# A change to a kernel

A Trainium2 kernel in raw Bass. Each change is traced through the code before it is run; then its result is given, and at the end why.

## The inputs

From the reference program:

~~~python
D_MODEL = 1024
BATCH = 1
SEQ = 512
DEPTH = 1
DEC_BATCH = 8
DEC_SEQ = 4
PAST_LEN = 4096
PAGE_SIZE = 128
N_HEADS_M = 4
HEAD_DIM_M = 256
D_MLSTM = N_HEADS_M * HEAD_DIM_M
MLSTM_CHUNK = 64
POOL_WINDOWS = (2, 4, 8, 16)
N_POOL_GROUPS = 4
POOL_GROUP_DIM = 128
D_POOL = N_POOL_GROUPS * POOL_GROUP_DIM
POOL_BUF = 15
N_EXPERTS = 16
N_EXPERT_GROUPS = 4
EXPERTS_PER_GROUP = N_EXPERTS // N_EXPERT_GROUPS
TOP_K = 2
D_EXPERT = 512
N_IN = 4 * D_MLSTM + 2 * N_HEADS_M + D_POOL + 2 * D_MODEL
ALPHA = (2 * DEPTH) ** 0.25
BETA = (8 * DEPTH) ** -0.25
LN_EPS = 1e-5
kernel_name = "xlstm_pool_moe_hybrid_step"
_drawn_inputs = setup_inputs
def setup_inputs(seed: int = 0) -> dict:
    key = jax.random.key(seed)
    ks = jax.random.split(key, 24)
    nrm = jax.random.normal
    H, dh = N_HEADS_M, HEAD_DIM_M
    forget_bias = jnp.linspace(3.0, 6.0, H)[None, :] + 0.1 * nrm(ks[7], (DEPTH, H))
    input_bias = 0.1 * nrm(ks[8], (DEPTH, H))
    return {
        "x_prompt": nrm(ks[0], (BATCH, SEQ, D_MODEL), jnp.float32),
        "x_sample": nrm(ks[1], (DEC_BATCH, DEC_SEQ, D_MODEL), jnp.float32),
        "state_C": nrm(ks[2], (DEPTH, DEC_BATCH, H, dh, dh), jnp.float32) * dh ** -0.5,
        "state_n": 0.5 * nrm(ks[3], (DEPTH, DEC_BATCH, H, dh), jnp.float32),
        "state_m": 0.5 * nrm(ks[4], (DEPTH, DEC_BATCH, H), jnp.float32),
        "state_pool": nrm(ks[5], (DEPTH, DEC_BATCH, POOL_BUF, D_POOL), jnp.float32),
        "w_in": nrm(ks[6], (DEPTH, D_MODEL, N_IN), jnp.float32) * D_MODEL ** -0.5,
        "b_gate": jnp.concatenate([input_bias, forget_bias], axis=-1).astype(jnp.float32),
        "hn_gain": 1.0 + 0.02 * nrm(ks[9], (DEPTH, H, dh), jnp.float32),
        "w_pool": nrm(ks[10], (DEPTH, N_POOL_GROUPS, POOL_GROUP_DIM, POOL_GROUP_DIM), jnp.float32) * POOL_GROUP_DIM ** -0.5,
        "pool_scale": 1.0 + 0.1 * nrm(ks[11], (DEPTH, D_POOL), jnp.float32),
        "w_proj_a": nrm(ks[12], (DEPTH, D_MLSTM, D_MODEL), jnp.float32) * D_MLSTM ** -0.5,
        "w_proj_b": nrm(ks[13], (DEPTH, D_POOL, D_MODEL), jnp.float32) * D_POOL ** -0.5,
        "w_out": nrm(ks[14], (DEPTH, D_MODEL, D_MODEL), jnp.float32) * (BETA * D_MODEL ** -0.5),
        "ln1_g": 1.0 + 0.02 * nrm(ks[15], (DEPTH, D_MODEL), jnp.float32),
        "ln1_b": 0.02 * nrm(ks[16], (DEPTH, D_MODEL), jnp.float32),
        "ln2_g": 1.0 + 0.02 * nrm(ks[17], (DEPTH, D_MODEL), jnp.float32),
        "ln2_b": 0.02 * nrm(ks[18], (DEPTH, D_MODEL), jnp.float32),
        "w_router": nrm(ks[19], (D_MODEL, N_EXPERTS), jnp.float32) * D_MODEL ** -0.5,
        "b_router": 0.01 * nrm(ks[20], (N_EXPERTS,), jnp.float32),
        "w_e_gate": nrm(ks[21], (DEPTH, N_EXPERTS, D_MODEL, D_EXPERT), jnp.float32) * D_MODEL ** -0.5,
        "w_e_up": nrm(ks[22], (DEPTH, N_EXPERTS, D_MODEL, D_EXPERT), jnp.float32) * D_MODEL ** -0.5,
        "w_e_down": nrm(ks[23], (DEPTH, N_EXPERTS, D_EXPERT, D_MODEL), jnp.float32) * (BETA * D_EXPERT ** -0.5),
    }
def setup_inputs(seed=0):
    import zlib
    import numpy as np
    out = dict(_drawn_inputs(seed))
    spreads = {}
    factors = {}
    for name, (base, spread) in spreads.items():
        noise = np.random.default_rng([zlib.crc32(name.encode()), seed]).standard_normal(out[name].shape)
        drawn = base * np.exp(spread * noise) if base else spread * noise
        out[name] = __import__('jax').numpy.asarray(drawn.astype(out[name].dtype))
    for name, factor in factors.items():
        out[name] = (out[name] * factor).astype(out[name].dtype)
    return out
~~~

## The kernel

This version passes the check below. Parts that the changes do not touch are left out, as marked.

~~~python
from contextlib import ExitStack
import concourse.bass as bass
from concourse import mybir
ALU = mybir.AluOpType
ACT = mybir.ActivationFunctionType
F32 = mybir.dt.float32
F32R = mybir.dt.float32r
BF16 = mybir.dt.bfloat16
I32 = mybir.dt.int32
U32 = mybir.dt.uint32
AX = mybir.AxisListType
P = 128
DM = 1024
SEQ, DB, DT = 512, 8, 4
NS = DB * DT
N = SEQ + NS
PT = SEQ // P
NT = PT + 1
HALF = N // 2
H, DH = 4, 256
NG, GD, BUF = 4, 128, 15
NE, EG, DE = 16, 4, 512
KT = DM // P
VW = DH + 2
ALPHA = 2.0 ** 0.25
# ... lines 26 to 28 left out
XTRA = 8
ROWS = [P] * PT + [NS]
CONST = {}
def _const_columns():
    at = 0
# ... lines 34 to 40 left out
C_O, C_U, C_O3, C_GA0, C_PB, C_PA0, C_MIX, C_WO, C_MOE = 12, 15, 17, 18, 20, 22, 23, 32, 36
RAW_SLOTS, SPLIT_SLOTS, MOE_SLOTS, EXPERT_SLOTS = 3, 3, 6, 4
CHUNK = 2048
def _wide_order():
    order = [("X", i) for i in range(NT)] + [("G",)]
# ... lines 46 to 48 left out
    for h in range(H):
        if h:
            order += [("S", h - 1, 0), ("S", h - 1, 1)]
        order += head(h + 1) if h < H - 1 else [("O", c) for c in range(6)]
# ... lines 53 to 65 stand in the diff
        self.sem, self.base, self.count, self.per, self.turn = sem, 0, 0, 0, 0
    def value(self):
        return self.turn * self.per + (self.base + self.count) if self.per else self.base + self.count
    def mark(self, ins):
        ins.then_inc(self.sem, 1)
# ... lines 71 to 73 left out
        self.base, self.count, self.per, self.turn = self.base + self.count, 0, per, turn
    def end(self, turns):
        assert self.count == self.per, (self.count, self.per)
        self.base, self.count, self.per, self.turn = self.base + self.per * turns, 0, 0, 0
def build(nc, consts, x_prompt, x_sample, state_C, state_n, state_m, state_pool, w_in, b_gate, hn_gain, w_pool,
# ... lines 79 to 83 left out
    def sem(name):
        sems[name] = ctx.enter_context(nc.semaphore(name))
        return sems[name]
# ... lines 87 to 92 left out
    def place(name, shape, dt, offset):
        return nc.alloc_sbuf_tensor_at(name, shape, dt, offset=offset)
    def size(shape, dt=F32):
        n = WIDTH[dt]
        for s in shape[1:]:
            n *= s
        return (n + 31) // 32 * 32
    def keep(name, shape, dt=F32):
        t = place(name, shape, dt, cursor[0])
        cursor[0] += size(shape, dt)
        return t
# ... lines 104 to 107 left out
    def lay(start, end, *items):
        out = []
        for name, shape, dt in items:
            out.append(place(name, shape, dt, start))
            start += size(shape, dt)
        assert start <= end, (items[-1][0], start - end)
        return out
    cst = keep("cst", [P, CW])
    def const(name, rows=P):
        a, w = CONST[name]
        return cst[0:rows, a:a + w]
# ... lines 119 to 126 left out
    pscale = keep("pscale", [P, NG])
    nn = keep("nn", [NS, DH])
    ntr = keep("ntr", [P, 2, DB, H])
    ch = [keep("ch0", [P, 32]), keep("ch1", [P, 32])]
    ncols = keep("ncols", [P, 72])
    nrows = keep("nrows", [72, P])
    held = keep("held", [1, 1])
    rsx = keep("rsx", [P, 1])
    den = keep("den", [P, 2, NT])
    hst = keep("hst", [P, NT, 6])
    hmv = keep("hmv", [P, NT, 2])
    hve = keep("hve", [P, NT])
    hrs = keep("hrs", [P, NT])
    hnm = keep("hnm", [P, NT])
    brt = keep("brt", [P, NE])
    wr = keep("wr", [P, KT, NE])
# ... lines 143 to 146 left out
    at_raw = cursor[0]
    raw = keep("raw", [P, RAW_SLOTS, CHUNK])
    XW = KT * N + 96
# ... lines 150 to 152 left out
    end = cursor[0]
    assert end <= limit, (end - limit)
    r_moe = r1 + 31744
    XT_END, HT_END = r_xt + 2 * XW * 4, r1
# ... lines 157 to 187 left out
    (mxl,) = lay(r_pool, r_mx, ("mxl", [P, XW], F32R))
    (mxh,) = lay(r_mx, end, ("mxh", [P, XW], F32R))
    x1, lng, lnb = lay(r_xt, XT_END, ("x1", [P, NT, DM], F32), ("lng", [P, DM], F32), ("lnb", [P, DM], F32))
    after_ln = r_xt + NT * DM * 4 + 2 * DM * 4
# ... lines 192 to 203 stand in the diff
        ("ctl", [P, XTRA + 1], I32))
    xg0, xg1, xgh0, xgh1, xgl0, xgl1, gs, hs, ys0, ys1, oh2 = lay(
# ... lines 206 to 211 stand in the diff
    def expert_slot(n):
        s = n % EXPERT_SLOTS
        return (split_hi[:, s, :], split_lo[:, s, :]) if s < SPLIT_SLOTS else (last_hi[:], last_lo[:])
    ya, ybk = lay(r_moe, end, ("ya", [P, NT, DM], F32), ("ybk", [P, NT, DM], F32))
    psum = ctx.enter_context(nc.psum_tensor("psum", [P, 8, 512], F32))
    def wide(j):
        return psum[:, 2 * (j % 2):2 * (j % 2) + 2, :]
    def narrow(j):
        return psum[:, 4 + j % 2, :]
# ... lines 221 to 224 left out
    id_in, cst_in, par_in, gate_in, wg_in, nn_in, spn_in, wp_in, x1in, ln_in, wr_in = (
        sem(n) for n in (
            "id_in", "cst_in", "par_in", "gate_in", "wg_in", "nn_in", "spn_in", "wp_in", "x1in", "ln_in", "wr_in"))
    x_in = [sem(f"x_in{i}") for i in range(NT)]
    raw_in = [sem(f"raw_in{i}") for i in range(RAW_SLOTS)]
    raw2_in = [sem(f"raw2_in{i}") for i in range(MOE_SLOTS)]
    c_in, c_out, cp_out, outs, m_out, n_out, pool_out = (
        sem(n) for n in ("c_in", "c_out", "cp_out", "outs", "m_out", "n_out", "pool_out"))
    w_hi, w_lo = sem("w_hi"), sem("w_lo")
    z_done, t_done, h_done = sem("z_done"), sem("t_done"), sem("h_done")
    z_free = [sem("z_free0"), sem("z_free1")]
    t_free = [sem("t_free0"), sem("t_free1")]
    h_free = [sem("h_free0"), sem("h_free1")]
    x_hi_ok, wgh_ok, wgl_ok, wgz_ok = (sem(n) for n in ("x_hi_ok", "wgh_ok", "wgl_ok", "wgz_ok"))
    dve, act, pool = sem("dve_step"), sem("act_step"), sem("pool_step")
    gate_m, gate_l, row_ok, em_ok, rows_dve = (
        sem(n) for n in ("gate_m", "gate_l", "row_ok", "em_ok", "rows_dve"))
    ready = sem("ready")
    diag_ok, e_ok, n_ok, qm_ok, var_ok, rstd_ok, hn_ok, c_upd, cp_ok, = (
        sem(n) for n in ("diag_ok", "e_ok", "n_ok", "qm_ok", "var_ok", "rstd_ok", "hn_ok", "c_upd", "cp_ok",
                         ))
    pt_ok, po_ok, pbh_ok, hg_ok, gh_ok, gl_ok, = (
        sem(n) for n in ("pt_ok", "po_ok", "pbh_ok", "hg_ok", "gh_ok",
# ... lines 248 to 257 stand in the diff
    g_in = [sem("g_in0"), sem("g_in1")]
    ys_out = [sem("ys_out0"), sem("ys_out1")]
    oh2_ok, ix2_done, ix2_ok, held_ok = (sem(n) for n in ("oh2_ok", "ix2_done", "ix2_ok", "held_ok"))
    yg_in = [sem(f"yg_in{i}") for i in range(NT)]
    xal_ok, dve_tail = sem("xal_ok"), sem("dve_tail")
    fin_ok, v2_ok, r2_ok, c2_ok, n2_ok, g2_ok = (sem(n) for n in ("fin_ok", "v2_ok", "r2_ok", "c2_ok", "n2_ok", "g2_ok"))
    def z_room(eng, j):
        if j >= 2:
            eng.wait_ge(z_free[j % 2], j // 2)
    def z_evacuated(eng, j):
        eng.wait_ge(z_free[j % 2], j // 2 + 1)
    def t_room(eng, j):
        if j >= 2:
            eng.wait_ge(t_free[j % 2], j // 2)
    def t_evacuated(eng, j):
        eng.wait_ge(t_free[j % 2], j // 2 + 1)
# ... lines 274 to 278 left out
    def chunk_end(c):
        if c < C_O:
            return Z[(("Q", c // 3, 1), ("K", c // 3, 1), ("W", c // 3))[c % 3]]
        if c < C_U:
            return Z["O", 2 * (c - C_O) + 1]
        if c < C_O3:
            return Z["U", 2 * (c - C_U) + 1]
        if c == C_O3:
            return Z["O", 7]
        if c < C_PB:
            return Z["M", 0, 2 * (c - C_GA0) + 1]
        if c < C_PA0:
            return Z["PB", 4 * (c - C_PB) + 3]
# ... lines 292 to 303 stand in the diff
        nc.vector.tensor_tensor(split_lo[:, slot, :], raw[:, c % RAW_SLOTS, :], split_hi[:, slot, :].bitcast(F32),
                                ALU.subtract).then_inc(w_lo, 1)
    def product3(out, a_hi, a_lo, b_hi, b_lo, first, last):
        nc.tensor.matmul(out, a_lo, b_hi, start=first, stop=False)
        nc.tensor.matmul(out, a_hi, b_lo, start=False, stop=False)
        return nc.tensor.matmul(out, a_hi, b_hi, start=False, stop=last)
    o_gate = [sga, sgb, sga, sgb, sga, sgb, sg0, sg1]
    def xcols(t, k, a, n):
        return t[:, k * N + a:k * N + a + n]
    whole = lambda c: slice(c * P, (c + 1) * P)
    PB_AT = [0, 512, 896, 1152]
    block = ctx.enter_context(nc.Block())
    @block.sync
    def _(sp):
        def load_chunk(c, src, k=KT):
# ... lines 319 to 325 left out
        def load_state(h):
            for dt in range(2):
                src = state_C[0][:, h, dt * P:(dt + 1) * P, :].rearrange("b p e -> p b e")
# ... lines 329 to 407 left out
        def expert_chunk(slot, n_wait, wt, e, half):
            if n_wait is not None:
                sp.wait_ge(w_lo, n_wait)
            if wt is w_e_down:
                dst = raw2[:, slot, :].rearrange("p (k n) -> p k n", k=2)
                src = wt[0][bass.ds(e, 1)].rearrange("o (p k) n -> p (o k) n", p=P)[:, 2 * half:2 * half + 2, :]
            else:
                dst = raw2[:, slot, :].rearrange("p (k n) -> p k n", k=4)
                src = wt[0][bass.ds(e, 1)].rearrange("o (p k) n -> p (o k) n", p=P)[:, 4 * half:4 * half + 4, :]
# ... lines 417 to 423 left out
        def store_rows():
            for i in range(NT):
                sp.wait_ge(x1_ok, i + 1)
                r = ROWS[i]
# ... lines 428 to 434 stand in the diff
            for j, (wt, half) in enumerate(((w_e_up, 0), (w_e_up, 1), (w_e_down, 0), (w_e_down, 1),
                                            (w_e_gate, 0), (w_e_gate, 1))):
                n = 6 + j
# ... lines 438 to 443 left out
        sp.wait_ge(xa_ok, 1)
# ... lines 445 to 464 left out
    def _(pl):
        minus_half = const("half")
# ... lines 467 to 480 left out
        for b in range(0, XTRA, 4):
            pl.dma_start(y_slots[(NE + b) * P:(NE + b + 4) * P, :].rearrange("(b p) d -> p b d", p=P),
                         x_hi[:, 0:4 * DM].bitcast(F32).rearrange("p (b d) -> p b d", b=4)).then_inc(y_out, 16)
        for h in range(H):
            pl.wait_ge(var_ok, h + 1)
            nc.gpsimd.tensor_tensor(hrs[:], hve[:], minus_half, ALU.pow).then_inc(rstd_ok, 1)
        for t in range(4):
            for c in range(2):
# ... lines 489 to 506 stand in the diff
        def gather(e):
            idx = bass.IndirectOffsetOnAxis(ap=idx_i[:, e:e + 1].bitcast(U32), axis=0)
            pl.indirect_dma_start(xg[e % 2][:], None, x1_rows, idx).then_inc(g_in[e % 2], 16)
# ... lines 510 to 512 left out
        pl.wait_ge(idx_ok, 1)
        pl.wait_ge(x1_out, 16 * NT)
        gather(0)
# ... lines 516 to 521 stand in the diff
                store_y(e - 4)
        for e in range(NE - 4, NE):
            store_y(e)
# ... lines 525 to 556 left out
    def _(ac):
# ... lines 558 to 714 left out
        for t in range(1, 4):
# ... lines 716 to 719 left out
            dense_split_hi(ac, c)
            mix_sig(t, 2)
            mix_sig(t, 3)
# ... lines 723 to 753 stand in the diff
            nc.scalar.mul(x1[0:r, i, :], x1[0:r, i, :], ALPHA).then_inc(xal_ok, 1)
        def split_x(e):
            nc.scalar.copy(xgh[e % 2][:], wide(0).rearrange("p b (q t) -> p (b q) t", q=4)).then_inc(xgh_ok, 1)
        def split_h():
            nc.scalar.copy(hth[:], psum[:, 6, :].rearrange("p (q t) -> p q t", q=4)).then_inc(hth_ok, 1)
        def gate_sigmoid():
            nc.scalar.activation(gs[:], psum[:, 2, :], ACT.Sigmoid).then_inc(sig_ok, 1)
        def store_rows_out(e):
            nc.scalar.copy(ys[e % 2][:].rearrange("p (b n) -> p b n", b=2), psum[:, 4:6, :]).then_inc(ya_ok, 1)
# ... lines 763 to 774 left out
        def turn(e, odd, last=False, y_used=None):
            n0 = 10 if odd else 16
            more = 16 * e - (16 if odd else 32)
            for j in range(6):
                if j == 1:
                    ac.wait_ge(w_used, 6 * e)
                    ac.wait_ge(hs_ok, e)
                    gate_sigmoid()
                if j == 4 and not last:
                    ac.wait_ge(xt_done, e + 2)
                    split_x(0 if odd else 1)
                if j < 4 or not last:
                    expert_hi(n0 - 2 + j, w_used, 6 * e + (j - 1), more)
            ac.wait_ge(w_used, 6 * e + 4)
            if y_used is not None:
                ac.wait_ge(*y_used)
            store_rows_out(0 if odd else 1)
            ac.wait_ge(hi_done, e + 1)
            split_h()
# ... lines 794 to 823 left out
    def _(ve_):
        v = nc.vector
        st = Steps(dve)
        def step(ins):
            ve_.wait_ge(dve, st.mark(ins))
        def bc(ap, axis, shape):
            return ap.unsqueeze(axis).to_broadcast(shape)
# ... lines 831 to 1113 left out
        def mix(t):
# ... lines 1115 to 1123 left out
            for c in range(2):
                ve_.wait_ge(mxh_ok, 2 * t + c + 1)
                at = slice((2 * t + c) * N, (2 * t + c + 1) * N)
                v.tensor_tensor(mxl[:, at], sg[c][:], mxh[:, at].bitcast(F32), ALU.subtract).then_inc(mxl_ok, 1)
        mix(0)
        dense_split_lo(ve_, C_MIX + 2)
        for t in range(1, 4):
            dense_split_lo(ve_, C_MIX + 3 * t)
# ... lines 1132 to 1158 stand in the diff
                last = v.bn_stats(lst[0:r, i, q, :], x1[0:r, i, 512 * q:512 * q + 512])
            step(last)
            step(v.bn_aggr(hmv[0:r, i, :], lst[0:r, i].rearrange("p q s -> p (q s)")))
            v.tensor_scalar(hve[0:r, i:i + 1], hmv[0:r, i, 1:2], EPS, None, ALU.add).then_inc(var_sem, 1)
        def row_shift(i, rstd_sem, out_sem):
            r = ROWS[i]
            ve_.wait_ge(rstd_sem, i + 1)
            v.scalar_tensor_tensor(hnm[0:r, i:i + 1], hmv[0:r, i, 0:1], -1.0, hrs[0:r, i:i + 1], ALU.mult, ALU.mult
                                   ).then_inc(out_sem, 1)
        def row_bias(i, in_sem, out_sem):
# ... lines 1169 to 1187 stand in the diff
        v.tensor_tensor(lg[0:NS, PT, :], logits[0:NS, PT, :], brt[0:NS, :], ALU.add).then_inc(t_free[T_LOGIT % 2], 1)
        t_evacuated(ve_, T_LOGIT)
        mx = rsm[:, 0, 0:NT]
# ... lines 1191 to 1199 stand in the diff
            step(v.memset(out[:, :, 0:1], 0.0))
            for k in range(1, 4):
                v.tensor_tensor(tmp[:, :, 0:k + 1], val[:, :, k:k + 1].to_broadcast([P, groups, k + 1]),
# ... lines 1203 to 1212 left out
        gsc, grk, gtm = (rsm[:, q, :] for q in (1, 2, 3))
        step(v.tensor_reduce(gsc, by4(tmp_r), AX.X, ALU.add))
        g4 = lambda t: t.rearrange("p (i g) -> p i g", g=EG)
# ... lines 1216 to 1269 stand in the diff
        def silu(done):
            ve_.wait_ge(sig_ok, done + 1)
            ve_.wait_ge(dve, st.mark(v.tensor_tensor(gs[:], psum[:, 2, :], gs[:], ALU.mult)))
        def times_up():
            v.tensor_tensor(hs[:], psum[:, 3, :], gs[:], ALU.mult).then_inc(hs_ok, 1)
        def h_low():
            v.tensor_tensor(htl[:], psum[:, 6, :].rearrange("p (q t) -> p q t", q=4), hth[:].bitcast(F32),
                            ALU.subtract).then_inc(htl_ok, 1)
# ... lines 1278 to 1284 left out
        ve_.wait_ge(w_used, 4)
        times_up()
        ve_.wait_ge(xgh_ok, 2)
# ... lines 1288 to 1293 stand in the diff
                if j == 4:
                    ve_.wait_ge(w_used, 6 * e + 2)
                    times_up()
                    if not last:
                        ve_.wait_ge(xgh_ok, e + 2)
                        x_low(0 if odd else 1)
                if j < 4 or not last:
                    moe_split_lo(n0 + j, 6 * e + (C_MOE + 3 + j))
                if j == 1:
                    silu(e)
# ... lines 1304 to 1310 stand in the diff
            turn(2 * t + 2, False)
            st.end(NE // 2 - 2)
        turn(NE - 1, True, True)
# ... lines 1314 to 1318 left out
                step(v.tensor_copy(bx, const("block")[:, bass.ds(j, 1)]))
# ... lines 1320 to 1322 left out
                    last = v.tensor_tensor(oh2[:, a], bc(const("slot"), 1, [P, NT, P]), bc(dx[:, a, :], 2, [P, NT, P]),
                                           ALU.is_equal)
# ... lines 1325 to 1353 left out
        step = step2
        for i in range(NT + 2):
            if i < NT:
# ... lines 1357 to 1362 left out
                v.tensor_scalar(hve[0:r, i:i + 1], hmv[0:r, i, 1:2], EPS, None, ALU.add).then_inc(v2_ok, 1)
# ... lines 1364 to 1368 left out
    def _(pe):
        mm = nc.tensor.matmul
        ident = const("ident")
# ... lines 1372 to 1377 stand in the diff
            r, j = ROWS[i], Z["X", i]
            pe.wait_ge(x_in[i], 16)
            z_room(pe, j)
# ... lines 1381 to 1383 left out
            last.then_inc(z_done, 1)
# ... lines 1385 to 1394 left out
        def half(j, a, c, col_, rhs_hi, rhs_lo, kk=KT, ks=None):
# ... lines 1396 to 1398 left out
            for k in range(kk) if ks is None else ks:
                w_h, w_l = chunk(c, k, col_, P, kk)
# ... lines 1401 to 1407 left out
        def value_part(h, part, parts):
            pairs = [(i, k) for i in range(NT) for k in range(KT)]
            n = len(pairs) // parts
            for i, k in pairs[part * n:part * n + n]:
# ... lines 1412 to 1416 left out
                w_h, w_l = chunk(3 * h + 2, k, 0, DH)
# ... lines 1418 to 1580 left out
        for g in range(NG):
# ... lines 1582 to 1586 left out
            last.then_inc(z_done, 1)
# ... lines 1588 to 1593 left out
        pe.wait_ge(gl_ok, KT)
        for t in range(4):
            for q in range(0 if t else 4, 6):
# ... lines 1597 to 1649 stand in the diff
            for k in range(KT):
                last = nc.tensor.transpose(out[:, k, :], cols[:, k, :], ident)
            last.then_inc(xt_done, 1)
        def up(e, n, bank, half):
            hi, lo = expert_slot(n)
            for k in range(4):
                at = slice(k * DE, (k + 1) * DE)
# ... lines 1657 to 1660 left out
        def down(n, half):
            hi, lo = expert_slot(n)
            for k in range(2):
                for a in range(2):
                    at = slice(k * DM + a * 512, k * DM + a * 512 + 512)
# ... lines 1666 to 1684 left out
        def turn(e, odd, n0, next_rows, first=False):
            pe.wait_ge(xgl_ok, e + 1)
            for j in range(4):
                pe.wait_ge(w_lo, 6 * e + (C_MOE + j - 1))
                up(1 if odd else 0, n0 + j, 2 + j // 2, j % 2)
            if next_rows is not None:
                pe.wait_ge(*next_rows)
                rows_in(0 if odd else 1)
            pe.wait_ge(htl_ok, e)
            if not first:
                pe.wait_ge(ya_ok, e - 1)
            for j in range(4, 6):
                pe.wait_ge(w_lo, 6 * e + (C_MOE + j - 1))
                down(n0 + j, j - 4)
# ... lines 1699 to 1705 stand in the diff
        turn(NE - 1, True, 16, None)
        pe.wait_ge(htl_ok, NE)
        pe.wait_ge(ya_ok, NE - 1)
        for j in range(2):
            pe.wait_ge(w_lo, C_MOE + 95 + j)
# ... lines 1711 to 1779 left out
~~~

## The check

Each version is built for the chip and then run in the instruction-level simulator with its race detector on. The run must end, and the outputs must be finite and agree with the reference within bounds. A version can fail by a data race, a semaphore race, a deadlock, NaN or inf, wrong values, a read of memory that it has not written, or a refusal by the build. The simulator fills memory that was never written with NaN and refuses most reads of bytes that still belong to an earlier tile.

## Change 1, to the kernel above

~~~diff
--- before.py
+++ after.py
@@ -53,13 +53,17 @@
     order += [("U", g) for g in range(NG)] + [("S", H - 1, 0), ("S", H - 1, 1), ("O", 6), ("O", 7)]
     order += [("M", 0, q) for q in range(4)] + [("P", g) for g in range(NG)] + [("PB", c) for c in range(KT)]
     order += [("M", 0, 4), ("M", 0, 5)] + [("M", t, q) for t in range(1, 4) for q in range(6)]
-    order += [("WO", i) for i in range(8)] + [("XT", i) for i in range(NT)]
+    order += [("WO", 0), ("WO", 1)]
+    for i in range(NT):
+        order += [("T", i)] + ([("XT", i - 1)] if i else [])
+    order += [("XT", NT - 1)]
     return {unit: i for i, unit in enumerate(order)}
 Z = _wide_order()
-J_WO, J_XT = Z["WO", 0], Z["XT", 0]
-T_COL, T_SIL, T_N, T_HEAD, T_POOL, T_PREV, T_POUT, T_NOUT, T_LOGIT, T_POS, T_CNT, T_IDX = (
-    0, 1, 2, 3, 51, 52, 53, 54, 55, 56, 57, 58)
+J_WO = Z["WO", 0]
+T_COL, T_SIL, T_N, T_HEAD, T_POOL, T_PREV, T_POUT, T_NOUT, T_LOGIT, T_POS = (
+    0, 1, 2, 3, 51, 52, 53, 54, 55, 56)
 T_PER_HEAD = 12
+OH_FIRST = (0, 4, 10, NE)
 H_PER_HEAD = 18
 class Steps:
     def __init__(self, sem):
@@ -192,12 +196,13 @@
     hth, htl = lay(after_ln, XT_END, ("hth", [P, 4, P], F32R), ("htl", [P, 4, P], F32R))
     raw2 = place("raw2", [P, MOE_SLOTS, CHUNK], F32, r_ht)
     assert r_ht + MOE_SLOTS * CHUNK * 4 <= r_moe
-    x1t, onehot = lay(r_moe, end, ("x1t", [P, KT, N], F32), ("onehot", [P, NT, NE, P], BF16))
-    rt = lay(r_moe + size([P, KT, N]) + NT * NE * P * 2, end, *[(f"rt{i}", [P, NT, NE], F32) for i in range(9)])
-    lg, pr, rk, tmp_r, sel, gate, s1, pos, dest = rt
-    (rsm,) = lay(after_ln, XT_END, ("rsm", [P, 6, NT * EG], F32))
-    gates_ab, dest_f, dx, cnt_v, ovf, incl, obase, zero16, idx_f, ovx, tok_bf, dest_i, idx_i, idx_c, ctl = lay(
-        after_ln + 2 * size([P, 4, P]), XT_END, ("gates_ab", [P, 2, NT], F32), ("dest_f", [P, 2, NT], F32),
+    at_route = at_raw + 2 * CHUNK * 4
+    x1t = [place(f"x1t{i}", [P, KT, P], F32, at_route + i * DM * 4) for i in range(2)]
+    onehot, s1, selb = lay(at_route, at_route + CHUNK * 4, ("onehot", [P, NT, 6, P], BF16), ("s1", [P, NT, NE], F32),
+                           ("selb", [P, NT, NE], BF16))
+    rsm, rk, before_b, ones_b, gates_ab, dest_f, dx, cnt_v, ovf, incl, obase, zero16, idx_f, ovx, tok_bf, dest_i, idx_i, idx_c, ctl = lay(
+        after_ln + 2 * size([P, 4, P]), XT_END, ("rsm", [P, 6, NT * EG], F32), ("rk", [P, NT, NE], F32),
+        ("before_b", [P, P], BF16), ("ones_b", [P, P], BF16), ("gates_ab", [P, 2, NT], F32), ("dest_f", [P, 2, NT], F32),
         ("dx", [P, 2, NT], F32), ("cnt_v", [P, NE], F32), ("ovf", [P, NE], F32), ("incl", [P, NE], F32),
         ("obase", [P, NE], F32), ("zero16", [P, NE], F32), ("idx_f", [P, 2 * NE], F32), ("ovx", [P, XTRA, NE], F32),
         ("tok_bf", [P, NT * 2], BF16), ("dest_i", [P, 2, NT], I32), ("idx_i", [P, NE], I32), ("idx_c", [P, 1], I32),
@@ -206,6 +211,10 @@
         r_moe, end, ("xg0", [P, DM], F32), ("xg1", [P, DM], F32), ("xgh0", [P, KT, P], F32R),
         ("xgh1", [P, KT, P], F32R), ("xgl0", [P, KT, P], F32R), ("xgl1", [P, KT, P], F32R), ("gs", [P, DE], F32),
         ("hs", [P, DE], F32), ("ys0", [P, DM], F32), ("ys1", [P, DM], F32), ("oh2", [P, 2, NT, P], BF16))
+    lg, pr, tmp_r, sel, gate, pos = lay(
+        r_moe + 9 * DM * 4 + 2 * NT * P * 2, end,
+        *[(n, [P, NT, NE], F32) for n in ("lg", "pr", "tmp_r", "sel", "gate", "pos")])
+    dest = lg
     xg, xgh, xgl, ys = (xg0, xg1), (xgh0, xgh1), (xgl0, xgl1), (ys0, ys1)
     last_hi = place("last_hi", [P, CHUNK], F32R, at_raw)
     last_lo = place("last_lo", [P, CHUNK], F32R, at_raw + CHUNK * 4)
@@ -248,10 +257,10 @@
                          "gl_ok", ))
     mt2_ok, mix_ok, mxh_ok, mxl_ok = (
         sem(n) for n in ("mt2_ok", "mix_ok", "mxh_ok", "mxl_ok"))
-    lv_ok, lr_ok, lc_ok, ln_ok, lg_ok, x1_out, x1_ok = (
-        sem(n) for n in ("lv_ok", "lr_ok", "lc_ok", "ln_ok", "lg_ok", "x1_out", "x1_ok"))
-    sh_ok, se_ok, sel_ok, oh_ok, idx_ok, xa_ok = (
-        sem(n) for n in ("sh_ok", "se_ok", "sel_ok", "oh_ok", "idx_ok", "xa_ok"))
+    lv_ok, lr_ok, x1_out, x1_ok = (sem(n) for n in ("lv_ok", "lr_ok", "x1_out", "x1_ok"))
+    warm_ok = sem("warm_ok")
+    sh_ok, se_ok, sel_ok, slot_ok, oh_ok, ix_done, idx_ok, xa_ok, bf_ok = (
+        sem(n) for n in ("sh_ok", "se_ok", "sel_ok", "slot_ok", "oh_ok", "ix_done", "idx_ok", "xa_ok", "bf_ok"))
     xt_done, xgh_ok, xgl_ok, w_used, sig_ok, hs_ok, hi_done, hth_ok, htl_ok, ya_ok, y_out = (
         sem(n) for n in ("xt_done", "xgh_ok", "xgl_ok", "w_used", "sig_ok", "hs_ok", "hi_done", "hth_ok",
                          "htl_ok", "ya_ok", "y_out"))
@@ -292,12 +301,21 @@
         if c < C_WO:
             t, q = divmod(c - C_PA0 + 2, 3)
             return Z["M", t, 2 * q + 1]
-        return J_WO + 2 * (c - C_WO) + 1
+        return Z["T", NT - 1]
     def dense_split_hi(eng, c):
         eng.wait_ge(raw_in[c % RAW_SLOTS], 16 * (c // RAW_SLOTS + 1))
         if c >= SPLIT_SLOTS:
             eng.wait_ge(z_done, chunk_end(c - SPLIT_SLOTS) + 1)
         nc.scalar.copy(split_hi[:, c % SPLIT_SLOTS, :], raw[:, c % RAW_SLOTS, :]).then_inc(w_hi, 1)
+    def out_split_hi(eng):
+        eng.wait_ge(raw_in[(C_WO + 3) % RAW_SLOTS], 16 * ((C_WO + 3) // RAW_SLOTS + 1))
+        eng.wait_ge(w_lo, C_WO + 2)
+        nc.scalar.copy(last_hi[:], raw[:, (C_WO + 3) % RAW_SLOTS, :]).then_inc(w_hi, 1)
+    def out_split_lo(eng):
+        eng.wait_ge(w_hi, C_WO + 4)
+        eng.wait_ge(w_lo, C_WO + 3)
+        nc.vector.tensor_tensor(last_lo[:], raw[:, (C_WO + 3) % RAW_SLOTS, :], last_hi[:].bitcast(F32), ALU.subtract
+                                ).then_inc(w_lo, 1)
     def dense_split_lo(eng, c):
         eng.wait_ge(w_hi, c + 1)
         slot = c % SPLIT_SLOTS
@@ -428,7 +446,6 @@
                 sp.dma_start(x1_rows[i * P:i * P + r, :], x1[0:r, i, :]).then_inc(x1_out, 16)
         store_rows()
         sp.wait_ge(x1_out, 16 * NT)
-        sp.wait_ge(lc_ok, NT)
         sp.dma_start(lng[:], ln2_g[0].partition_broadcast(P)).then_inc(ln_in, 16)
         sp.dma_start(lnb[:], ln2_b[0].partition_broadcast(P)).then_inc(ln_in, 16)
         with sp.Fori(1, NE - 1) as e:
@@ -489,18 +506,11 @@
                 z_evacuated(pl, Z["M", t, 2 + c])
                 z_evacuated(pl, Z["PB", 2 * t + c])
                 nc.gpsimd.tensor_tensor(sg[2 + c][:], sg[2 + c][:], yb[:, 2 * t + c, :], ALU.mult).then_inc(mt2_ok, 1)
-        for i in range(NT + 1):
-            if i < NT:
-                r = ROWS[i]
-                pl.wait_ge(lv_ok, i + 1)
-                nc.gpsimd.tensor_tensor(hrs[0:r, i:i + 1], hve[0:r, i:i + 1], minus_half[0:r, 0:1],
-                                        ALU.pow).then_inc(lr_ok, 1)
-            if i == 1:
-                pl.wait_ge(ln_in, 32)
-            if i:
-                r = ROWS[i - 1]
-                pl.wait_ge(ln_ok, i)
-                nc.gpsimd.tensor_tensor(x1[0:r, i - 1, :], x1[0:r, i - 1, :], lng[0:r, :], ALU.mult).then_inc(lg_ok, 1)
+        for i in range(NT):
+            r = ROWS[i]
+            pl.wait_ge(lv_ok, i + 1)
+            nc.gpsimd.tensor_tensor(hrs[0:r, i:i + 1], hve[0:r, i:i + 1], minus_half[0:r, 0:1],
+                                    ALU.pow).then_inc(lr_ok, 1)
         def hold():
             nc.gpsimd.tensor_tensor(held[:], minus_half[0:1, 0:1], minus_half[0:1, 0:1], ALU.add
                                     ).then_inc(held_ok, 1)
@@ -516,6 +526,8 @@
         gather(1)
         pl.wait_ge(y_out, 32)
         for e in range(2, NE):
+            if e in OH_FIRST:
+                pl.wait_ge(idx_ok, OH_FIRST.index(e) + 1)
             pl.wait_ge(xt_done, e - 1)
             gather(e)
             if e >= 4:
@@ -723,31 +735,26 @@
             dense_split_hi(ac, c + 1)
             mix_high(t)
             dense_split_hi(ac, c + 2)
-        dense_split_hi(ac, C_WO + 3)
+        out_split_hi(ac)
         def expert_hi(n, used_sem, used, in_more=0, slot=None):
             ac.wait_ge(raw2_in[n % MOE_SLOTS], in_more + 16 * (n // MOE_SLOTS + 1))
             ac.wait_ge(used_sem, used)
             hi, _ = expert_slot(n if slot is None else slot)
             nc.scalar.copy(hi, raw2[:, n % MOE_SLOTS, :]).then_inc(w_hi, 1)
+        def evac_x1t(i):
+            r, j = ROWS[i], Z["XT", i]
+            ac.wait_ge(z_done, j + 1)
+            src = wide(j).rearrange("p b (q t) -> p (b q) t", q=4)[:, :, 0:r]
+            nc.scalar.copy(x1t[i % 2][:, :, 0:r], src).then_inc(z_free[j % 2], 1)
+        for i in range(NT - 1):
+            evac_x1t(i)
         for n in range(3):
-            expert_hi(n, z_done, chunk_end(C_MOE + n - 3) + 1)
-        expert_hi(3, w_lo, C_MOE)
-        def evac_x1t(i):
-            ac.wait_ge(z_done, J_XT + i + 1)
-            r = ROWS[i]
-            src = wide(J_XT + i).rearrange("p b (q t) -> p (b q) t", q=4)[:, :, 0:r]
-            nc.scalar.copy(x1t[:, :, i * P:i * P + r], src).then_inc(z_free[(J_XT + i) % 2], 1)
-        for i in range(NT):
-            r = ROWS[i]
-            ac.wait_ge(lc_ok, i + 1)
-            nc.scalar.activation(x1[0:r, i, :], x1[0:r, i, :], ACT.Identity, scale=hrs[0:r, i:i + 1],
-                                 bias=hnm[0:r, i:i + 1]).then_inc(ln_ok, 1)
-            if i >= 2:
-                evac_x1t(i - 2)
-        evac_x1t(NT - 2)
+            expert_hi(n, z_done, Z["T", NT - 1] + 1)
         evac_x1t(NT - 1)
         ac.wait_ge(sh_ok, 1)
         nc.scalar.activation(pr[:], lg[:], ACT.Exp).then_inc(se_ok, 1)
+        expert_hi(3, z_done, Z["T", NT - 1] + 1)
+        nc.scalar.activation(held[:], held[:], ACT.Sigmoid).then_inc(warm_ok, 1)
         ac.wait_ge(x1_out, 16 * NT)
         for i in range(NT):
             r = ROWS[i]
@@ -1132,27 +1139,22 @@
             dense_split_lo(ve_, C_MIX + 3 * t + 1)
             mix(t)
             dense_split_lo(ve_, C_MIX + 3 * t + 2)
+        out_split_lo(ve_)
         def moe_split_lo(n, hi_count):
             ve_.wait_ge(w_hi, hi_count)
             hi, lo = expert_slot(n)
             v.tensor_tensor(lo, raw2[:, n % MOE_SLOTS, :], hi.bitcast(F32), ALU.subtract).then_inc(w_lo, 1)
+        v.tensor_copy(before_b[:], const("before"))
+        v.tensor_copy(ones_b[:], const("ones"))
+        v.tensor_copy(tok_bf[:], const("tokid"))
+        v.memset(zero16[:], 0.0).then_inc(bf_ok, 1)
         ve_.wait_ge(x1in, 16 * NT)
-        for q in range(4):
-            at = slice(256 * q, 256 * q + 256)
-            j = J_WO + 2 * q
+        for a, (r, t) in enumerate(((P, slice(0, PT)), (NS, slice(PT, NT)))):
+            j = J_WO + a
             ve_.wait_ge(z_done, j + 1)
-            v.scalar_tensor_tensor(x1[:, 0:PT, at], x1[:, 0:PT, at], ALPHA,
-                                   wide(j).rearrange("p b (q n) -> p (b q) n", q=2), ALU.mult, ALU.add
+            src = wide(j).rearrange("p b (q n) -> p (b q) n", q=2)[0:r, 0:t.stop - t.start, :]
+            v.scalar_tensor_tensor(x1[0:r, t, 0:256], x1[0:r, t, 0:256], ALPHA, src, ALU.mult, ALU.add
                                    ).then_inc(z_free[j % 2], 1)
-            ve_.wait_ge(z_done, j + 2)
-            v.scalar_tensor_tensor(x1[0:NS, PT, at], x1[0:NS, PT, at], ALPHA, wide(j + 1)[0:NS, 0, 0:256], ALU.mult,
-                                   ALU.add).then_inc(z_free[(j + 1) % 2], 1)
-            if q == 0:
-                dense_split_lo(ve_, C_WO + 3)
-            elif q < 3:
-                moe_split_lo(q - 1, C_MOE + q)
-        z_evacuated(ve_, J_WO + 6)
-        z_evacuated(ve_, J_WO + 7)
         def row_stats(i, var_sem):
             r = ROWS[i]
             for q in range(2):
@@ -1169,19 +1171,24 @@
             r = ROWS[i]
             ve_.wait_ge(in_sem, i + 1)
             v.tensor_tensor(x1[0:r, i, :], x1[0:r, i, :], lnb[0:r, :], ALU.add).then_inc(out_sem, 1)
+        step(v.memset(lg[:], 0.0))
         ve_.wait_ge(ln_in, 32)
-        for i in range(NT + 2):
-            if i < NT:
-                row_stats(i, lv_ok)
-            if 1 <= i <= NT:
-                row_shift(i - 1, lr_ok, lc_ok)
-            if i >= 2:
-                row_bias(i - 2, lg_ok, x1_ok)
-        moe_split_lo(2, C_MOE + 3)
-        moe_split_lo(3, C_MOE + 4)
-        v.memset(lg[:], 0.0)
-        v.tensor_copy(tok_bf[:], const("tokid"))
-        step(v.memset(zero16[:], 0.0))
+        for i in range(NT):
+            r, j = ROWS[i], Z["T", i]
+            ve_.wait_ge(z_done, j + 1)
+            v.scalar_tensor_tensor(x1[0:r, i, 256:DM], x1[0:r, i, 256:DM], ALPHA,
+                                   wide(j).rearrange("p b n -> p (b n)")[0:r, 0:DM - 256], ALU.mult, ALU.add
+                                   ).then_inc(z_free[j % 2], 1)
+            z_evacuated(ve_, J_WO)
+            z_evacuated(ve_, J_WO + 1)
+            z_evacuated(ve_, j)
+            row_stats(i, lv_ok)
+            step(v.scalar_tensor_tensor(x1[0:r, i, :], x1[0:r, i, :], hmv[0:r, i, 0:1], lng[0:r, :], ALU.subtract,
+                                        ALU.mult))
+            ve_.wait_ge(lr_ok, i + 1)
+            v.scalar_tensor_tensor(x1[0:r, i, :], x1[0:r, i, :], hrs[0:r, i:i + 1], lnb[0:r, :], ALU.mult, ALU.add
+                                   ).then_inc(x1_ok, 1)
+        moe_split_lo(0, C_MOE + 1)
         ve_.wait_ge(t_done, T_LOGIT + 1)
         logits = narrow(T_LOGIT)[:, 0:NT * NE].rearrange("p (i e) -> p i e", i=NT)
         v.tensor_tensor(lg[:, 0:PT, :], logits[:, 0:PT, :], bc(brt[:], 1, [P, PT, NE]), ALU.add)
@@ -1191,9 +1198,6 @@
         step(v.tensor_reduce(mx, lg[:], AX.X, ALU.max))
         v.tensor_tensor(lg[:], lg[:], bc(mx, 2, [P, NT, NE]), ALU.subtract).then_inc(sh_ok, 1)
         ve_.wait_ge(se_ok, 1)
-        step(v.tensor_reduce(rsm[:, 1, 0:NT], pr[:], AX.X, ALU.add))
-        step(v.reciprocal(rsm[:, 0, 0:NT], rsm[:, 1, 0:NT]))
-        step(v.tensor_tensor(pr[:], pr[:], bc(rsm[:, 0, 0:NT], 2, [P, NT, NE]), ALU.mult))
         def rank(out, tmp, val, groups):
             step(v.tensor_tensor(out[:, :, 1:4], val[:, :, 0:1].to_broadcast([P, groups, 3]), val[:, :, 1:4],
                                  ALU.is_ge))
@@ -1216,54 +1220,67 @@
         rank(g4(grk), g4(gtm), g4(gsc), NT)
         step(v.tensor_scalar(gtm, grk, 0.5, None, ALU.is_lt))
         step(v.tensor_tensor(by4(sel), by4(sel), bc(gtm, 2, [P, NT * EG, 4]), ALU.mult))
-        v.tensor_tensor(sel[:], sel[:], bc(const("valid"), 2, [P, NT, NE]), ALU.mult).then_inc(sel_ok, 1)
+        v.tensor_tensor(selb[:], sel[:], bc(const("valid"), 2, [P, NT, NE]), ALU.mult).then_inc(sel_ok, 1)
         ve_.wait_ge(sel_ok, 1)
+        step(v.tensor_tensor(sel[:], sel[:], bc(const("valid"), 2, [P, NT, NE]), ALU.mult))
+        step(v.tensor_tensor(gate[:], pr[:], sel[:], ALU.mult))
+        step(v.tensor_reduce(rsm[:, 0, 0:NT], gate[:], AX.X, ALU.add))
         ve_.wait_ge(t_done, T_POS + 1)
+        counts = narrow(T_POS)[:, NT * NE:(NT + 1) * NE]
+        v.tensor_copy(cnt_v[:], counts)
         step(v.tensor_copy(pos[:], narrow(T_POS)[:, 0:NT * NE].rearrange("p (i e) -> p i e", i=NT)))
         step(v.scalar_tensor_tensor(tmp_r[:], pos[:], 1.0, sel[:], ALU.add, ALU.mult))
-        step(v.tensor_scalar(tmp_r[:], tmp_r[:], -1.0, None, ALU.add))
-        for i in range(NT):
-            v.tensor_tensor(onehot[:, i], bc(const("slot"), 1, [P, NE, P]), bc(tmp_r[:, i, :], 2, [P, NE, P]),
-                            ALU.is_equal).then_inc(oh_ok, 1)
-        step(v.tensor_tensor(gate[:], pr[:], sel[:], ALU.mult))
-        step(v.tensor_reduce(rsm[:, 0, 0:NT], gate[:], AX.X, ALU.add))
+        v.tensor_scalar(tmp_r[:], tmp_r[:], -1.0, None, ALU.add).then_inc(slot_ok, 1)
+        ve_.wait_ge(slot_ok, 1)
+        def slots_of(g):
+            e0, e1 = OH_FIRST[g], OH_FIRST[g + 1]
+            for i in range(NT):
+                last = v.tensor_tensor(onehot[:, i, 0:e1 - e0], bc(const("slot"), 1, [P, e1 - e0, P]),
+                                       bc(tmp_r[:, i, e0:e1], 2, [P, e1 - e0, P]), ALU.is_equal)
+            last.then_inc(oh_ok, 1)
+        slots_of(0)
         step(v.tensor_scalar(rsm[:, 0, 0:NT], rsm[:, 0, 0:NT], 1e-37, None, ALU.max))
         step(v.reciprocal(rsm[:, 4, 0:NT], rsm[:, 0, 0:NT]))
         step(v.tensor_tensor(gate[:], gate[:], bc(rsm[:, 4, 0:NT], 2, [P, NT, NE]), ALU.mult))
         step(v.tensor_scalar(s1[:], rk[:], 0.5, None, ALU.is_lt))
-        step(v.tensor_tensor(s1[:], s1[:], sel[:], ALU.mult))
-        step(v.tensor_tensor(tmp_r[:], gate[:], s1[:], ALU.mult))
-        step(v.tensor_reduce(gates_ab[:, 0, :], tmp_r[:], AX.X, ALU.add))
-        step(v.tensor_tensor(rk[:], sel[:], s1[:], ALU.subtract))
-        step(v.tensor_tensor(tmp_r[:], gate[:], rk[:], ALU.mult))
-        step(v.tensor_reduce(gates_ab[:, 1, :], tmp_r[:], AX.X, ALU.add))
-        ve_.wait_ge(t_done, T_IDX + 1)
-        step(v.tensor_copy(idx_f[:], narrow(T_IDX)[:, 0:2 * NE]))
-        pair = idx_f[:].rearrange("p (e q) -> p e q", q=2)
-        v.scalar_tensor_tensor(idx_i[:].unsqueeze(2), pair[:, :, 1:2], float(P), pair[:, :, 0:1], ALU.mult, ALU.add
-                               ).then_inc(idx_ok, 1)
-        ve_.wait_ge(t_done, T_CNT + 1)
-        step(v.tensor_copy(cnt_v[:], narrow(T_CNT)[:, 0:NE]))
-        step(v.tensor_scalar(ovf[:], cnt_v[:], float(P), None, ALU.is_gt))
-        for k in range(2, 5):
-            step(v.scalar_tensor_tensor(ovf[:], cnt_v[:], float(P * k), ovf[:], ALU.is_gt, ALU.add))
-        step(v.tensor_tensor_scan(incl[:], ovf[:], zero16[:], 0.0, ALU.add, ALU.add))
-        step(v.tensor_tensor(obase[:], incl[:], ovf[:], ALU.subtract))
-        step(v.tensor_tensor(obase[:], obase[:], const("expert"), ALU.subtract))
-        step(v.tensor_scalar(obase[:], obase[:], 15.0, None, ALU.add))
-        step(v.tensor_scalar(dest[:], pos[:], float(P), None, ALU.is_ge))
-        step(v.tensor_tensor(dest[:], dest[:], bc(obase[:], 1, [P, NT, NE]), ALU.mult))
-        step(v.tensor_tensor(dest[:], dest[:], bc(const("expert"), 1, [P, NT, NE]), ALU.add))
-        step(v.scalar_tensor_tensor(dest[:], dest[:], float(P), pos[:], ALU.mult, ALU.add))
-        for a, s_ in enumerate((s1, rk)):
-            step(v.tensor_tensor(tmp_r[:], dest[:], s_[:], ALU.mult))
-            step(v.tensor_reduce(dest_f[:, a, :], tmp_r[:], AX.X, ALU.add))
-        v.tensor_copy(dest_i[:], dest_f[:])
-        step(v.tensor_tensor(ovx[:], bc(incl[:], 1, [P, XTRA, NE]), bc(const("block"), 2, [P, XTRA, NE]), ALU.is_le))
-        step(v.tensor_reduce(cnt_v[:, 0:XTRA], ovx[:], AX.X, ALU.add))
-        step(v.tensor_scalar(cnt_v[:, 0:XTRA], cnt_v[:, 0:XTRA], float(NE - 1), None, ALU.min))
-        step(v.tensor_copy(cnt_v[:, XTRA:XTRA + 1], incl[:, NE - 1:NE]))
-        v.tensor_copy(ctl[:], cnt_v[:, 0:XTRA + 1]).then_inc(xa_ok, 1)
+        def rows_of(g):
+            e0, e1 = OH_FIRST[g], OH_FIRST[g + 1]
+            ve_.wait_ge(ix_done, g + 1)
+            step(v.tensor_copy(idx_f[:, 2 * e0:2 * e1], psum[:, 7, 2 * e0:2 * e1]))
+            pair = idx_f[:, 2 * e0:2 * e1].rearrange("p (e q) -> p e q", q=2)
+            v.scalar_tensor_tensor(idx_i[:, e0:e1].unsqueeze(2), pair[:, :, 1:2], float(P), pair[:, :, 0:1], ALU.mult,
+                                   ALU.add).then_inc(idx_ok, 1)
+        rows_of(0)
+        for n in range(1, 4):
+            moe_split_lo(n, C_MOE + n + 1)
+        def gates_and_slots():
+            choice = v.tensor_tensor
+            step(choice(s1[:], s1[:], sel[:], ALU.mult))
+            step(choice(lg[:], gate[:], s1[:], ALU.mult))
+            step(v.tensor_reduce(gates_ab[:, 0, :], lg[:], AX.X, ALU.add))
+            step(choice(rk[:], sel[:], s1[:], ALU.subtract))
+            step(choice(lg[:], gate[:], rk[:], ALU.mult))
+            step(v.tensor_reduce(gates_ab[:, 1, :], lg[:], AX.X, ALU.add))
+            step(v.tensor_scalar(ovf[:], cnt_v[:], float(P), None, ALU.is_gt))
+            for k in range(2, 5):
+                step(v.scalar_tensor_tensor(ovf[:], cnt_v[:], float(P * k), ovf[:], ALU.is_gt, ALU.add))
+            step(v.tensor_tensor_scan(incl[:], ovf[:], zero16[:], 0.0, ALU.add, ALU.add))
+            step(v.tensor_tensor(obase[:], incl[:], ovf[:], ALU.subtract))
+            step(v.tensor_tensor(obase[:], obase[:], const("expert"), ALU.subtract))
+            step(v.tensor_scalar(obase[:], obase[:], 15.0, None, ALU.add))
+            step(v.tensor_scalar(dest[:], pos[:], float(P), None, ALU.is_ge))
+            step(v.tensor_tensor(dest[:], dest[:], bc(obase[:], 1, [P, NT, NE]), ALU.mult))
+            step(v.tensor_tensor(dest[:], dest[:], bc(const("expert"), 1, [P, NT, NE]), ALU.add))
+            step(v.scalar_tensor_tensor(dest[:], dest[:], float(P), pos[:], ALU.mult, ALU.add))
+            for a, s_ in enumerate((s1, rk)):
+                step(v.tensor_tensor(gate[:], dest[:], s_[:], ALU.mult))
+                step(v.tensor_reduce(dest_f[:, a, :], gate[:], AX.X, ALU.add))
+            v.tensor_copy(dest_i[:], dest_f[:])
+            step(v.tensor_tensor(ovx[:], bc(incl[:], 1, [P, XTRA, NE]), bc(const("block"), 2, [P, XTRA, NE]), ALU.is_le))
+            step(v.tensor_reduce(cnt_v[:, 0:XTRA], ovx[:], AX.X, ALU.add))
+            step(v.tensor_scalar(cnt_v[:, 0:XTRA], cnt_v[:, 0:XTRA], float(NE - 1), None, ALU.min))
+            step(v.tensor_copy(cnt_v[:, XTRA:XTRA + 1], incl[:, NE - 1:NE]))
+            v.tensor_copy(ctl[:], cnt_v[:, 0:XTRA + 1]).then_inc(xa_ok, 1)
         def x_low(e):
             v.tensor_tensor(xgl[e % 2][:], wide(0).rearrange("p b (q t) -> p (b q) t", q=4),
                             xgh[e % 2][:].bitcast(F32), ALU.subtract).then_inc(xgl_ok, 1)
@@ -1288,6 +1305,7 @@
         x_low(1)
         ve_.wait_ge(hth_ok, 1)
         h_low()
+        slots_of(1)
         def turn(e, odd, last=False):
             n0 = 8 if odd else 14
             for j in range(6):
@@ -1304,7 +1322,11 @@
             ve_.wait_ge(hth_ok, e + 1)
             h_low()
         turn(1, True)
+        rows_of(1)
+        slots_of(2)
         turn(2, False)
+        rows_of(2)
+        gates_and_slots()
         with ve_.Fori(1, NE // 2 - 1) as t:
             st.loop(t - 1, 2)
             turn(2 * t + 1, True)
@@ -1372,6 +1394,8 @@
         def chunk(c, k, a, n, kk=KT):
             slot, w = c % SPLIT_SLOTS, CHUNK // kk
             at = slice(k * w + a, k * w + a + n)
+            if c == C_WO + 3:
+                return last_hi[:, at], last_lo[:, at]
             return split_hi[:, slot, at], split_lo[:, slot, at]
         pe.wait_ge(id_in, 16)
         for i in range(NT):
@@ -1597,53 +1621,69 @@
                 hi, lo = (g_hi, g_lo) if q >= 4 else (x_hi, x_lo)
                 project(Z["M", t, q], C_MIX + 3 * (t - 1) + q // 2, (q % 2) * P, hi, lo)
         pe.wait_ge(mxl_ok, KT)
-        for q in range(4):
-            pe.wait_ge(w_lo, C_WO + q + 1)
-            for i in range(NT):
-                j = J_WO + 2 * q + i // PT
-                if i % PT == 0:
-                    z_room(pe, j)
-                out = wide(j).rearrange("p b (q n) -> p (b q) n", q=2)[:, i % PT, :]
-                for k in range(KT):
-                    w_h, w_l = chunk(C_WO + q, k, 0, 256)
-                    last = product3(out, xcols(mxh, k, i * P, P), xcols(mxl, k, i * P, P), w_h, w_l, k == 0,
-                                    k == KT - 1)
-                if i >= PT - 1:
-                    last.then_inc(z_done, 1)
+        def out_rows(i, q, out):
+            for k in range(KT):
+                w_h, w_l = chunk(C_WO + q, k, 0, 256)
+                last = product3(out, xcols(mxh, k, i * P, P), xcols(mxl, k, i * P, P), w_h, w_l, k == 0, k == KT - 1)
+            return last
+        pe.wait_ge(w_lo, C_WO + 1)
         for i in range(NT):
-            r, j = ROWS[i], J_XT + i
+            j = J_WO + i // PT
+            if i % PT == 0:
+                z_room(pe, j)
+            last = out_rows(i, 0, wide(j).rearrange("p b (q n) -> p (b q) n", q=2)[:, i % PT, :])
+            if i >= PT - 1:
+                last.then_inc(z_done, 1)
+        def rest_of_rows(i):
+            j = Z["T", i]
+            z_room(pe, j)
+            for q in range(1, 4):
+                pe.wait_ge(w_lo, C_WO + q + 1)
+                last = out_rows(i, q, wide(j).rearrange("p b (q n) -> p (b q) n", q=2)[:, q - 1, :])
+            last.then_inc(z_done, 1)
+        def x1_columns(i):
+            r, j = ROWS[i], Z["XT", i]
             pe.wait_ge(x1_ok, i + 1)
             z_room(pe, j)
             out = wide(j).rearrange("p b (q t) -> p (b q) t", q=4)
             for k in range(KT):
                 last = nc.tensor.transpose(out[:, k, 0:r], x1[0:r, i, whole(k)], ident[0:r, 0:r])
             last.then_inc(z_done, 1)
+        def logits_in(i):
+            r = ROWS[i]
+            z_evacuated(pe, Z["XT", i])
+            for k in range(KT):
+                last = mm(narrow(T_LOGIT)[0:r, i * NE:(i + 1) * NE], x1t[i % 2][:, k, 0:r], wr[:, k, :],
+                          start=k == 0, stop=k == KT - 1)
+            return last
         pe.wait_ge(wr_in, 16)
         t_room(pe, T_LOGIT)
-        for i in range(NT):
-            r = ROWS[i]
-            z_evacuated(pe, J_XT + i)
-            for k in range(KT):
-                last = mm(narrow(T_LOGIT)[0:r, i * NE:(i + 1) * NE], x1t[:, k, i * P:i * P + r], wr[:, k, :],
-                          start=k == 0, stop=k == KT - 1)
-        last.then_inc(t_done, 1)
+        rest_of_rows(0)
+        for i in range(1, NT):
+            rest_of_rows(i)
+            if i >= 2:
+                logits_in(i - 2)
+            x1_columns(i - 1)
+        logits_in(NT - 2)
+        x1_columns(NT - 1)
+        logits_in(NT - 1).then_inc(t_done, 1)
+        pe.wait_ge(bf_ok, 1)
         pe.wait_ge(sel_ok, 1)
-        for i in range(NT):
-            out = narrow(T_POS)[:, i * NE:(i + 1) * NE]
-            for k in range(i):
-                mm(out, const("ones"), sel[:, k, :], start=k == 0, stop=False)
-            last = mm(out, const("before"), sel[:, i, :], start=i == 0, stop=True)
-        last.then_inc(t_done, 1)
-        t_evacuated(pe, T_LOGIT)
-        for i in range(NT):
-            last = mm(narrow(T_CNT)[:, 0:NE], const("ones"), sel[:, i, :], start=i == 0, stop=i == NT - 1)
-        last.then_inc(t_done, 1)
-        pe.wait_ge(oh_ok, NT)
-        for e in range(NE):
-            for i in range(NT):
-                last = mm(narrow(T_IDX)[:, 2 * e:2 * e + 2], onehot[:, i, e, :], tok_bf[:, 2 * i:2 * i + 2],
-                          start=i == 0, stop=i == NT - 1)
-        last.then_inc(t_done, 1)
+        t_room(pe, T_POS)
+        out = narrow(T_POS)
+        chosen = selb[:].rearrange("p i e -> p (i e)")
+        mm(out[:, 0:NE], before_b[:], chosen[:, 0:NE], start=True, stop=True)
+        for k in range(1, NT + 1):
+            mm(out[:, k * NE:(NT + 1) * NE], ones_b[:], chosen[:, 0:(NT + 1 - k) * NE], start=k == 1, stop=False)
+        mm(out[:, NE:NT * NE], before_b[:], chosen[:, NE:NT * NE], start=False, stop=True).then_inc(t_done, 1)
+        def rows_of(g):
+            pe.wait_ge(oh_ok, g + 1)
+            for e in range(OH_FIRST[g], OH_FIRST[g + 1]):
+                for i in range(NT):
+                    last = mm(psum[:, 7, 2 * e:2 * e + 2], onehot[:, i, e - OH_FIRST[g], :], tok_bf[:, 2 * i:2 * i + 2],
+                              start=i == 0, stop=i == NT - 1)
+            last.then_inc(ix_done, 1)
+        rows_of(0)
         def rows_in(e):
             out = wide(0).rearrange("p b (q t) -> p (b q) t", q=4)
             cols = xg[e % 2][:].rearrange("t (p k) -> t k p", k=KT)
@@ -1699,7 +1739,11 @@
             pe.wait_ge(hs_ok, e + 1)
             hidden_in()
         turn(1, True, 4, (g_in[0], 32), first=True)
-        with pe.Fori(1, NE // 2 - 1) as t:
+        rows_of(1)
+        turn(2, False, 10, (g_in[1], 32))
+        rows_of(2)
+        turn(3, True, 16, (g_in[0], 48))
+        with pe.Fori(2, NE // 2 - 1) as t:
             turn(2 * t, False, 10, (g_in[1], 16 * t + 16))
             turn(2 * t + 1, True, 16, (g_in[0], 16 * t + 32))
         turn(NE - 2, False, 10, (g_in[1], 16 * (NE // 2)))
~~~

### Trace

1. Hunks in order.
   - `_wide_order`: WO0, WO1, then T and XT interleaved. T_CNT and T_IDX go, and OH_FIRST arrives.
   - Layout: x1t becomes two tiles in raw slot 2, followed there by onehot, s1 and selb. rsm, rk, before_b and ones_b go after htl. lg, pr, tmp_r, sel, gate and pos go after oh2.
   - Semaphores: lc_ok, ln_ok and lg_ok go. slot_ok, ix_done, bf_ok and warm_ok arrive.
   - Chunk 35 is split into last_hi/last_lo.
   - SP drops its lc_ok wait. Pool drops the gain multiply and gathers in stages on idx_ok.
   - ACT evacuates XT0 to XT3 before the expert splits and runs a Sigmoid on `held`.
   - DVE gets a new layer norm, a bf16 selection, and staged slots and indices.
   - PE interleaves rows, transposes and logits, does one combined T_POS product, and puts the index products in bank 7.

2. PE order against Z. With J = J_WO: WO0=J, WO1=J+1, T0=J+2, T1=J+3, XT0=J+4, T2=J+5, XT1=J+6, T3=J+7, XT2=J+8, T4=J+9, XT3=J+10, XT4=J+11. PE issues rest(0); rest(1), XT0; rest(2), logits(0), XT1; rest(3), logits(1), XT2; rest(4), logits(2), XT3; logits(3), XT4, logits(4). The orders agree.

3. Can DVE and ACT, both incrementing z_free, confuse a wait? Each `z_room` of j needs the evacuation of j-2 in the same parity. T2 (J+5) waits for T1, and XT3 (J+10) waits for XT2. One increment is outstanding per parity, so the counts are unambiguous.

4. Does ACT's new order deadlock? evac 0 to 3 need XT0 to XT3. These need x1_ok 1 to 4 and DVE, and DVE needs T results, lr_ok and ln_in. DVE then waits w_hi 37 from `expert_hi(0)`, which waits for T4. T4 is already done by XT3. XT4 needs T4 evacuated, which DVE did. No cycle.

5. Chunk 35 uses raw slot 35%3=2. last_hi lies over raw slot 0 (chunk 33) and last_lo over raw slot 1 (chunk 34). `out_split_hi` waits w_lo 34, so chunk 33 is consumed. `out_split_lo` waits w_lo 35, so chunk 34 is consumed. PE waits w_lo 36 at q=3 and selects last_hi/last_lo for that chunk. Expert slot 3 overwrites last_hi only after Z T4.

6. x1t over raw slot 2: evac 0 follows XT0, whose PE stream already waited w_lo 36, so the raw reads are over. evac 2 reuses x1t[0]: its z_done XT2 comes after logits(0) and logits(1) in PE order, and the Trainium skill's tensor page says matmuls complete in program order. evac 3 follows logits(2). evac 4 follows logits(3). The reuse closes.

7. onehot is 5*6*128*2 = 7680 bytes, s1 320, selb 160: 8160 of 8192. They overlap x1t. DVE writes selb only after T_LOGIT is done, so every x1t read has ended.

8. Region after htl: offset 32768 of 35584 leaves 2816. The items are 480+320+256+256+192+320+128+512+32+64+64+32+64 = 2720 bytes. It fits.

9. before_b and tok_bf lie over x_lo's tail. Is PE still reading x_lo? `dense_split_lo(34)` waits w_hi 35, and that hi split waits chunk_end(31) = Z[M,3,5], the last M product. Those reads are finished before the copies.

10. New pools against the expert buffers: xg, xgh, xgl, gs, hs and ys come to nine 4096-byte units, and oh2 takes 2560. lg starts exactly at +39424, so gathers and turns cannot overwrite tmp_r, pos or sel.

11. `step(v.memset(lg[:], 0.0))` now runs while PE still reads mxh and mxl for T0 to T4. Does lg at r_moe+39424 touch mxh at r_mx? The lines that set r_mx and r_pool are left out. If mxl began at r_moe and mxh followed it directly, the pair would end at +35584, below lg. The question stays a risk with no printed proof.

12. T_POS product. The first matmul writes columns 0:16 with start. k=1 starts 16:96, clearing bits but leaving data, and columns 0:16 are complete. k=2..5 add onto narrower tails. Column i receives chosen 0..i-1, and block 5 receives all five: the count. The last product adds `before` on 16:80. One start is followed by adds on written columns, so the values are right. 0/1 in BF16 is exact, and sums are fp32.

13. Bank 7: each two-column group finishes before the next start. DVE copies group 0 with a step before `slots_of(1)` increments oh_ok to 2, and PE's `rows_of(1)` waits for 2, so no bank conflict. onehot is rewritten only after ix_done g+1. Group sizes are 4, 6 and 6, within six slots. Pool waits idx_ok 2 at e=4 and 3 at e=10.

14. Staging progress: PE turn 1 brings rows 2 and turn 2 brings rows 3, with turn 3 the first to need gather(4). `rows_of(1)` follows turn 1 on both engines. For the loop, PE's peeled turns use 32 and 48, equal to the formulas at t=1. DVE's Steps base is static before `st.loop`. The bookkeeping holds.

15. Removed waits: SP's lc_ok wait guarded lng. All reads of the ln1 values in lng and lnb are now on DVE before x1_ok 5, which `store_rows` awaits. The layer norm computes (x-mean)*g, then *rstd+b, with a step between. hmv is read after its step. Dropping softmax normalisation leaves ranks and the renormalised gates the same up to rounding.

16. `nc.scalar.activation(held[:], held[:], ACT.Sigmoid)` reads held. The printed writer is Pool's `hold`, whose calls are in left-out lines. Is held written earlier? No printed line shows it. The result feeds only held, so no output value depends on it. A refusal for an unwritten read, or a race with `hold`, is possible but not established.

17. Weighing: the main reuses (x1t, last_hi, onehot, bank 7, z slots) close on printed waits. The riskiest new access is the held read, with the early lg memset behind it; both rest on omitted lines. The onehot reuse, the central new hazard, is closed by `ve_.wait_ge(ix_done, g + 1)`. A pass is the likelier forecast.

Verdict before the run: it passes the check (chance of passing: 66 in 100).

### Result

The version read memory that it had not written, or went out of bounds.

~~~text
RuntimeError: Attempt to read data for sbuf tensor held_65 (id: 22) accessed memory that's uninitialized
~~~

## Trying a fix

Step 16 found it: `held_65` is the tile `held`, which the added Sigmoid reads before any write. The repair reads a loaded constant instead. Its result goes to a private tile, because writing `held` could race with Pool's `hold`.

~~~diff
--- before.py
+++ after.py
@@ -201,6 +201,6 @@
     onehot, s1, selb = lay(at_route, at_route + CHUNK * 4, ("onehot", [P, NT, 6, P], BF16), ("s1", [P, NT, NE], F32),
                            ("selb", [P, NT, NE], BF16))
-    rsm, rk, before_b, ones_b, gates_ab, dest_f, dx, cnt_v, ovf, incl, obase, zero16, idx_f, ovx, tok_bf, dest_i, idx_i, idx_c, ctl = lay(
-        after_ln + 2 * size([P, 4, P]), XT_END, ("rsm", [P, 6, NT * EG], F32), ("rk", [P, NT, NE], F32),
+    warm, rsm, rk, before_b, ones_b, gates_ab, dest_f, dx, cnt_v, ovf, incl, obase, zero16, idx_f, ovx, tok_bf, dest_i, idx_i, idx_c, ctl = lay(
+        after_ln + 2 * size([P, 4, P]), XT_END, ("warm", [1, 1], F32), ("rsm", [P, 6, NT * EG], F32), ("rk", [P, NT, NE], F32),
         ("before_b", [P, P], BF16), ("ones_b", [P, P], BF16), ("gates_ab", [P, 2, NT], F32), ("dest_f", [P, 2, NT], F32),
         ("dx", [P, 2, NT], F32), ("cnt_v", [P, NE], F32), ("ovf", [P, NE], F32), ("incl", [P, NE], F32),
@@ -755,5 +755,5 @@
         nc.scalar.activation(pr[:], lg[:], ACT.Exp).then_inc(se_ok, 1)
         expert_hi(3, z_done, Z["T", NT - 1] + 1)
-        nc.scalar.activation(held[:], held[:], ACT.Sigmoid).then_inc(warm_ok, 1)
+        nc.scalar.activation(warm[:], const("half")[0:1, 0:1], ACT.Sigmoid).then_inc(warm_ok, 1)
         ac.wait_ge(x1_out, 16 * NT)
         for i in range(NT):
~~~

The Sigmoid now reads `cst`, loaded by then, and its output has no other user. The `warm` tile adds 32 bytes, so the layout takes 2752 of 2816. ACT has waited for T4 by then, after the last PE reads of `x_lo`, which likely held these bytes. The failed run stopped at this instruction, so later index staging or turn counts may still hide a second fault, and the early `lg` memset still rests on left-out offsets. A pass is likelier. Chance of passing: 77 in 100.

The patched version passed the check.

The run confirms that the constant input cures the unwritten read, and that 2752 bytes fit; the patched version was not run on a chip. No wait is added and the Sigmoid stays in place. No run tested the separate output tile alone. A possible race with `hold`, the constant being "loaded by then" and `x_lo` having held these bytes are guesses at left-out lines. `warm_ok` still has no printed waiter.

## Why change 1 failed

The deciding rule comes from the check: a read of never-written memory like this Sigmoid's is refused, whatever becomes of the result. Before the change no printed line read `held`; Pool's `hold()` takes its operands from `minus_half`.

The line is likely a table warm-up, a purpose that does not depend on the input value. On the printed code only the checker objects. A chip was not run.

The trace in hindsight. Step 16 left its question open as "possible but not established", and step 17 carried that into "A pass is the likelier forecast". That "no output value depends on it" does not answer a check that refuses unwritten reads.

The printed order gave more than step 16 used. Every wait between the last `evac_x1t` and the Sigmoid is visible, and none names `held_ok`. On the printed lines `sh_ok` depends on Pool only as far as `lr_ok`, whose increments stand before `def hold()`. So no printed wait put a `hold` write before the read. The calls of `hold` and SP's waits before the loads that `raw2_in` counts are in left-out lines, so this is as far as the printed code goes.

Step 11 named the early `lg` memset as a second risk. The patched version keeps that line and passed, so the simulator found no fault there. The byte counts in steps 7, 8 and 10 (8160, 2720 and 39424) recount correctly, and so does the order of units in step 2.

Step 15 is wrong that SP's `lc_ok` wait guarded `lng`. `lc_ok` was incremented by `row_shift`, which does not read `lng`, and Pool's multiply by `lng` came after it. The old reads were covered by `x1_ok`, which `store_rows` awaits, so the removal is still safe.

To carry over. When a change adds a dummy activation to warm a table, treat its input as a real read: name the instruction that wrote those bytes and what orders that write before the read. An unused result excuses nothing under a checker that refuses unwritten memory.
